# A change to a kernel

A Trainium2 kernel in raw Bass. Each change is traced through the code before it is run; then its result is given, and at the end why.

## The inputs

From the reference program:

~~~python
D_MODEL = 1024
BATCH = 1
SEQ = 512
DEPTH = 2
DEC_BATCH = 8
DEC_SEQ = 1
PAST_LEN = 1024
PAGE_SIZE = 128
F32 = jnp.float32
HEAD_DIM = 64
POOL_WINDOWS = (2, 4, 8, 16)
POOL_GROUPS = len(POOL_WINDOWS)
POOL_DIM = D_MODEL // 4
POOL_GROUP = POOL_DIM // POOL_GROUPS
POOL_BUF = max(POOL_WINDOWS) - 1
NSA_DIM = D_MODEL - POOL_DIM
NSA_HEADS = NSA_DIM // HEAD_DIM
NSA_KV_HEADS = 4
NSA_REP = NSA_HEADS // NSA_KV_HEADS
KV_DIM = NSA_KV_HEADS * HEAD_DIM
CMP_LEN = 32
CMP_STRIDE = 16
SLC_LEN = 64
SLC_TOP = 16
WINDOW = 512
QBLOCK = 128
IN_DIM_EVEN = POOL_DIM + NSA_DIM + 6 * KV_DIM + 3 * NSA_HEADS
RWKV_HEAD = 64
RWKV_HEADS = D_MODEL // RWKV_HEAD
DECAY_LORA = 64
AAA_LORA = 64
MV_LORA = 32
GATE_LORA = 128
LN_X_EPS = 64e-5
D_FF = 4 * D_MODEL
PLE_DIM = 256
RMS_EPS = 1e-6
N_EVEN = (DEPTH + 1) // 2
N_ODD = DEPTH // 2
NEG_INF = -1e30
SEL_BIG = 1e9
kernel_name = 'pool_nsa_rwkv7_hybrid_step'
~~~

The reference program's inputs, by name, type and shape:

~~~text
x_prompt: float32 [1, 512, 1024]
x_sample: float32 [8, 1, 1024]
cache_k: float32 [1, 80, 128, 2, 4, 64]
cache_v: float32 [1, 80, 128, 2, 4, 64]
page_table: int32 [8, 8]
state_win_k: float32 [1, 8, 512, 4, 64]
state_win_v: float32 [1, 8, 512, 4, 64]
state_pool: float32 [1, 8, 15, 256]
state_shift: float32 [1, 8, 1024]
state_wkv: float32 [1, 8, 16, 64, 64]
p_prompt: float32 [2, 1, 512, 256]
p_sample: float32 [2, 8, 1, 256]
norm_mix: float32 [2, 1024]
norm_mlp: float32 [2, 1024]
norm_ple: float32 [2, 1024]
mlp_w1: float32 [2, 1024, 4096]
mlp_w2: float32 [2, 4096, 1024]
ple_proj: float32 [2, 256, 1024]
ple_gate: float32 [2, 1024, 1024]
even_w_in: float32 [1, 1024, 2596]
even_w_out: float32 [1, 1024, 1024]
pool_w: float32 [1, 4, 64, 64]
pool_scale: float32 [1, 256]
q_gain: float32 [1, 64]
k_gain: float32 [1, 3, 64]
cmp_pe: float32 [1, 2, 32, 64]
cmp_w: float32 [1, 2, 32, 64, 64]
rwkv_mu: float32 [1, 6, 1024]
rwkv_wr: float32 [1, 1024, 1024]
rwkv_wk: float32 [1, 1024, 1024]
rwkv_wv: float32 [1, 1024, 1024]
rwkv_wo: float32 [1, 1024, 1024]
rwkv_w0: float32 [1, 1024]
rwkv_w1: float32 [1, 1024, 64]
rwkv_w2: float32 [1, 64, 1024]
rwkv_a0: float32 [1, 1024]
rwkv_a1: float32 [1, 1024, 64]
rwkv_a2: float32 [1, 64, 1024]
rwkv_v0: float32 [0, 1024]
rwkv_v1: float32 [0, 1024, 32]
rwkv_v2: float32 [0, 32, 1024]
rwkv_g1: float32 [1, 1024, 128]
rwkv_g2: float32 [1, 128, 1024]
rwkv_kk: float32 [1, 1024]
rwkv_ka: float32 [1, 1024]
rwkv_rk: float32 [1, 16, 64]
rwkv_lnw: float32 [1, 1024]
rwkv_lnb: float32 [1, 1024]
~~~

## The kernel

This version passes the check below. Parts that the changes do not touch are left out, as marked.

~~~python
import math
from contextlib import ExitStack
import numpy as np
# ... lines 4 to 9 stand in the diff
AX = mybir.AxisListType
D, SEQ, NS, PAST, PAGE = 1024, 512, 8, 1024, 128
T = SEQ + NS
HT = T // 2
KC = D // 128
# ... lines 15 to 17 left out
WIN = 512
# ... lines 19 to 21 left out
UW = 2048
RING = 4
FF = 4 * D
# ... lines 25 to 29 left out
V_MIX, V_MLP, V_PLE, V_MU = 0, 16, 32, 48
V_W0, V_A0, V_KK, V_KA, V_RK, V_LNW, V_LNB = (96 + 8 * i for i in range(7))
V_PS, V_QG, V_KG = 152, 154, 155
NV = 158
# ... lines 34 to 36 left out
TAIL = 16 + 16 + 4 + 1
U_R = U_T0 + TAIL
U_WO = U_R + 12
# ... lines 40 to 97 left out
def build(nc, a, o):
    with ExitStack() as top:
        sb = lambda ctx, name, shape, dt=F32: ctx.enter_context(nc.sbuf_tensor(name, shape, dt))
        sem = lambda name: top.enter_context(nc.semaphore(name))
        P = top.enter_context(nc.psum_tensor("P", [128, 8, 512], F32))
        h = sb(top, "h", [128, KC, T])
        vec = sb(top, "vec", [128, NV])
        ring = sb(top, "ring", [128, RING, UW])
# ... lines 106 to 108 left out
        rstd = sb(top, "rstd", [128, T])
        fixed_in = sem("fixed_in")
# ... lines 111 to 116 stand in the diff
        ssum_ready = sem("ssum_ready")
        rvar_ready = sem("rvar_ready")
        rstd_ready = sem("rstd_ready")
# ... lines 120 to 126 stand in the diff
                self.eng, self.sem, self.key = eng, s, key
                state.setdefault(key, 0)
# ... lines 129 to 132 left out
        halves = lambda ap: ap.rearrange("p (a b) -> p a b", a=2)
        def stream_weights(sp, upto):
# ... lines 135 to 141 stand in the diff
            first = state["tile"]
            n = first
            for g in range(0, len(units), per_group):
                n += 2 * times
                for u in units[g:g + per_group]:
# ... lines 147 to 181 stand in the diff
                for hf in range(2):
# ... lines 183 to 189 stand in the diff
            dve.wait_ge(rstd_ready, i + 1)
# ... lines 191 to 207 stand in the diff
                n2 = n1 + 1
# ... lines 209 to 261 stand in the diff
                Z = sb(c0, "Z", [128, 20, T])
                gates = sb(c0, "gates", [128, NQ + 1, 3 * HEADS])
# ... lines 264 to 267 left out
                KB = lambda b, gp: 8 + 2 * b + gp
                project_in(xn, Z, gates)
                pool_and_values(xn, Z, Vt, Vn)
                with ExitStack() as c1:
                    VCt = sb(c1, "VCt", [64, NS, 256])
                    compress_and_score(xn, Z, KCb, VCt, VCp, KB)
                    sample_attention(xn, gates, Vn, VCt)
# ... lines 275 to 297 stand in the diff
                zsq_ready = sem("zsq_ready")
# ... lines 299 to 302 left out
                units = list(range(U_IN, U_IN + 10))
                first = plan(units)
                i = state["norm"]
                state["norm"] += 1
# ... lines 307 to 313 stand in the diff
                        stream_weights(sp, U_IN + 10 + RING)
# ... lines 315 to 322 stand in the diff
                            n = 128 if t < NQ else NS
# ... lines 324 to 327 left out
                        for j in range(len(normed)):
# ... lines 329 to 331 left out
                            for hf in range(2):
                                mm = pe.matmul(P[:, 4 + 2 * (j % 2) + hf, 0:HT], headones[:, :],
                                               zsq[:, j % 2, hf * HT:(hf + 1) * HT], start=True, stop=True)
                            mm.then_inc(zss_ready, 1)
# ... lines 336 to 342 stand in the diff
                        act.wait_ge(logits_ready, 1)
# ... lines 344 to 346 left out
                        act.wait_ge(tile_free, last)
# ... lines 348 to 354 left out
                                   .then_inc(zsq_ready, 1)
# ... lines 356 to 362 stand in the diff
                                                   P[:, 4 + 2 * (j % 2):6 + 2 * (j % 2), 0:HT],
                                                   1.0 / HD, EPS, ALU.mult, ALU.add))
                            dve.reciprocal(zr[:, j % 2, :], zr[:, j % 2, :]).then_inc(zvar_ready, 1)
                            dve.wait_ge(zroot_ready, j + 1)
                            col = V_QG if j < 6 else V_KG + 1 + (j - 6) // 2
                            step(dve.scalar_tensor_tensor(out=Z[:, c, :], in0=Z[:, c, :], scalar=vec[:, col:col + 1],
                                                          in1=zr[:, j % 2, :], op0=ALU.mult, op1=ALU.mult))
        def pool_and_values(mix, Z, Vt, Vn):
            with ExitStack() as ctx:
# ... lines 372 to 386 left out
                landed = state["stage"]
                state["stores"] += 48
                W = (2, 4, 8, 16)
                with nc.Block(no_gpsimd_drain=True) as block:
                    @block.sync
                    def _(sp):
                        sp.dma_start(inv[:, :, :], a["invcnt"]).then_inc(stage_in, 16)
                        sp.dma_start(past[:, :, :, :], a["state_pool"]).then_inc(stage_in, 16)
                        sp.dma_start(pw[:, :, :], a["pool_w"]).then_inc(stage_in, 16)
                        sp.dma_start(o["kv"], Z[:, 8:20, :]).then_inc(stores, 16)
                        sp.dma_start(o["pool_p"], Z[:, 0:2, SEQ - 15:SEQ]).then_inc(stores, 16)
                        sp.wait_ge(rows_ready, 1)
                        sp.dma_start(o["pool_s"], newpast[:, :, :, :]).then_inc(stores, 16)
                        sp.wait_ge(stores, state["stores"])
# ... lines 401 to 422 left out
                    def _(act):
                        for b in range(2):
                            for gp in range(2):
                                act.wait_ge(turned, 2 * b + gp + 1)
                                act.activation(Vt[:, b, :, gp * 128:(gp + 1) * 128],
                                               P[:, 2 * b + gp, :].rearrange("p (t d) -> p t d", t=NQ),
                                               ACT.Copy).then_inc(vcopied, 1)
                        act.wait_ge(turned, 5)
                        act.activation(Vn[:, :, :], P[0:NS, 4, :].rearrange("p (b d) -> p b d", b=2),
                                       ACT.Copy).then_inc(vcopied, 1)
                    @block.vector
                    def _(dve):
# ... lines 435 to 441 left out
                        src = ext
                        for gi, w in enumerate(W):
                            dst = (wa, wb)[gi % 2]
# ... lines 445 to 449 left out
                            src = dst
# ... lines 451 to 629 left out
        def sample_attention(mix, gates, Vn, VCt):
            with ExitStack() as ctx:
                S = sb(ctx, "S", [128, NCOL])
# ... lines 633 to 780 left out
        def prompt_attention(mix, Z, gates, Vt, VCp, KCb, KB):
            with ExitStack() as ctx:
# ... lines 783 to 788 left out
                S = sb(ctx, "S_", [128, 3, 2, 512])
# ... lines 790 to 812 left out
                with nc.Block(no_gpsimd_drain=True) as block:
                    @block.sync
                    def _(sp):
                        sp.dma_start(cbias[:, :, :, :], a["cmpbias"]).then_inc(stage_in, 16)
                        sp.dma_start(cok[:, :, :, :], a["cmpok"]).then_inc(stage_in, 16)
                        sp.dma_start(dist[:, :], a["dist"]).then_inc(stage_in, 16)
                    @block.tensor
                    def _(pe):
# ... lines 821 to 860 left out
                        def values(u):
# ... lines 862 to 871 left out
                            for b in range(2):
                                for t in range(i + 1):
                                    pe.matmul(out, Vt[:, b, t, d], PT[:, u % 2, b, t * 128:t * 128 + 128],
                                              start=first, stop=False)
                                    first = False
# ... lines 877 to 909 left out
                    def _(dve):
# ... lines 911 to 934 left out
                        def copy_out(pair):
                            dve.wait_ge(o_done, 8 * (pair + 1))
                            dve.tensor_copy(mix[:, 2 + pair, 0:SEQ], P[:, 6 + pair % 2, :]).then_inc(o_copied, 1)
                        for u in range(NUN + 1):
# ... lines 939 to 953 left out
                            if u >= 1:
# ... lines 955 to 958 left out
                                sums = st[:, v % 3, 2:4]
# ... lines 960 to 968 left out
                                copy_out((u - 10) // 8)
                        copy_out(NUN // 8 - 1)
        def layer1():
            with ExitStack() as c0:
                R, K, V = (sb(c0, n, [128, KC, T]) for n in ("R", "K", "V"))
                tg = sb(c0, "tg", [128, T])
                tw = sb(c0, "tw", [64, T])
                ta = sb(c0, "ta", [64, T])
                mix_and_project(R, K, V, tw, ta, tg)
                L = sb(c0, "L", [128, KC, T])
                A = sb(c0, "A", [128, KC, T])
                N_ = sb(c0, "N_", [128, KC, T])
                rates(R, K, L, A, N_, tw, ta)
                chunks(R, K, V, L, A, N_)
                sample_state(R, K, V, L, A, N_)
                output(R, K, V, L, A, tg)
        def mix_and_project(R, K, V, tw, ta, tg):
# ... lines 986 to 1002 stand in the diff
                state["stage"] += 64
                landed = state["stage"]
                state["stores"] += 16
# ... lines 1006 to 1018 stand in the diff
                        for j in range(3):
                            w, _, n, _ = ORDER[j][1]
# ... lines 1021 to 1041 stand in the diff
                                   .then_inc(tile_free, 1)
                    @block.vector
                    def _(dve):
                        step = Chain(dve, dve_step, "dve")
                        norm_dve(dve, step, i, xn, V_MIX + KC)
                        dve.wait_ge(xn_ready, (i + 1) * KC)
                        dve.wait_ge(stage_in, landed)
# ... lines 1049 to 1066 stand in the diff
                a2 = sb(ctx, "a2", [64, D])
                sq = sb(ctx, "sq2", [128, 2, T])
# ... lines 1069 to 1075 left out
                landed = state["stage"]
                with nc.Block(no_gpsimd_drain=True) as block:
                    @block.sync
                    def _(sp):
                        sp.dma_start(w2[:, :], a["rwkv_w2"]).then_inc(stage_in, 16)
                        sp.dma_start(a2[:, :], a["rwkv_a2"]).then_inc(stage_in, 16)
                    @block.tensor
                    def _(pe):
                        pe.wait_ge(stage_in, landed)
# ... lines 1085 to 1102 left out
                    def _(act):
                        for n in range(2 * KC):
                            dst, col = ((L, V_W0), (A, V_A0))[n // KC]
                            m = n % KC
                            act.wait_ge(lo_done, n + 1)
                            act.activation(halves(dst[:, m, :]), P[:, 2 * (n % 2):2 * (n % 2) + 2, 0:HT], ACT.Sigmoid,
                                           bias=vec[:, col + m:col + m + 1]).then_inc(lo_free, 1)
# ... lines 1110 to 1140 left out
        def chunks(R, K, V, L, A, N_):
            with ExitStack() as ctx:
# ... lines 1143 to 1163 left out
                S = sb(ctx, "S1", [128, KC, CH])
# ... lines 1165 to 1176 left out
                    def _(sp):
                        for dst, src in ((tri[:, :], "tri"), (level[:, :, :], "level"), (ident2[:, :], "ident2"),
                                         (restart[:, :, :], "restart")):
                            sp.dma_start(dst, a[src]).then_inc(stage_in, 16)
                        sp.wait_ge(x_ready, NCH + 1)
                        sp.dma_start(o["wkv_p"], X[:, :, :]).then_inc(stores, 16)
                        sp.wait_ge(stores, state["stores"])
# ... lines 1184 to 1419 left out
        def sample_state(R, K, V, L, A, N_):
            with ExitStack() as ctx:
                ident2 = sb(ctx, "ident3", [128, 64])
                S = sb(ctx, "Ss", [128, NS, KC, HD])
# ... lines 1424 to 1437 left out
                    def _(sp):
                        sp.dma_start(ident2[:, :], a["ident2"]).then_inc(stage_in, 16)
                        sp.dma_start(S[:, :, :, :], a["state_wkv"]).then_inc(stage_in, 16)
                        stream_weights(sp, U_WO + RING)
                        sp.wait_ge(out_ready, 1)
                        sp.dma_start(o["wkv_s"], S[:, :, :, :]).then_inc(stores, 16)
                        sp.wait_ge(stores, state["stores"])
                    @block.tensor
                    def _(pe):
                        for v in range(VECS):
                            for s in range(NS):
                                n = NS * v + s
                                pe.wait_ge(dg_ready, n + 1)
                                if v:
                                    pe.wait_ge(spread_read, n - NS + 1)
                                pe.matmul(P[:, s, :], headones[:, :], dg[:, s, :, :].rearrange("p n j -> p (n j)"),
                                          start=True, stop=True).then_inc(spread, 1)
                    @block.scalar
                    def _(act):
                        act.activation(L[:, :, SEQ:T], L[:, :, SEQ:T], ACT.Exp).then_inc(dec_ready, 1)
# ... lines 1458 to 1496 left out
        def output(R, K, V, O, B, tg):
            with ExitStack() as ctx:
# ... lines 1499 to 1503 left out
                n_read = sem("n_read")
# ... lines 1505 to 1507 left out
                landed = state["stage"]
                with nc.Block(no_gpsimd_drain=True) as block:
                    @block.sync
                    def _(sp):
                        sp.dma_start(g2[:, :], a["rwkv_g2"]).then_inc(stage_in, 16)
                    @block.tensor
                    def _(pe):
                        pe.wait_ge(stage_in, landed)
                        for m in range(KC):
                            if m:
                                pe.wait_ge(n_read, m)
# ... lines 1519 to 1529 left out
                    def _(act):
                        for m in range(KC):
                            act.wait_ge(n_var, m + 1)
                            act.activation(rs[:, :], rs[:, :], ACT.Sqrt).then_inc(n_root, 1)
                    @block.vector
                    def _(dve):
                        step = Chain(dve, dve_step, "dve")
                        sums = lambda j: P[:, 2 * j:2 * j + 2, 0:HT]
                        col = lambda c, m: vec[:, c + m:c + m + 1]
                        for m in range(KC):
                            x = O[:, m, :]
                            step(dve.tensor_tensor(q[:, 1, :], R[:, m, :], K[:, m, :], ALU.mult))
                            dve.tensor_scalar(q[:, 1, :], q[:, 1, :], col(V_RK, m), None, ALU.mult).then_inc(n_ready, 1)
# ... lines 1543 to 1551 left out
                            step(dve.scalar_tensor_tensor(out=x, in0=x, scalar=col(V_LNW, m), in1=rs[:, :],
                                                          op0=ALU.mult, op1=ALU.mult))
                            step(dve.scalar_tensor_tensor(out=x, in0=x, scalar=col(V_LNB, m), in1=q[:, 1, :],
                                                          op0=ALU.add, op1=ALU.add))
                            dve.tensor_tensor(halves(x), halves(x), sums(2), ALU.mult).then_inc(n_read, 1)
                            dve.wait_ge(n_read, m + 1)
                add_product(O, list(range(U_WO, U_WO + 4)), "wo")
        with nc.Block(no_gpsimd_drain=True) as block:
            @block.sync
            def _(sp):
                sp.dma_start(h[:, :, :], a["x"]).then_inc(fixed_in, 16)
                sp.dma_start(vec[:, :], a["vec"]).then_inc(fixed_in, 16)
                sp.dma_start(ones[:, :], a["ones"]).then_inc(fixed_in, 16)
                sp.dma_start(ident[:, :], a["ident"]).then_inc(fixed_in, 16)
                sp.dma_start(headones[:, :], a["headones"]).then_inc(fixed_in, 16)
                stream_weights(sp, RING)
                sp.wait_ge(fixed_in, 80)
# ... lines 1569 to 1572 left out
        with nc.Block(no_gpsimd_drain=True) as block:
            @block.sync
            def _(sp):
                sp.dma_start(o["y"], h[:, :, :]).then_inc(stores, 16)
                state["stores"] += 16
                sp.wait_ge(stores, state["stores"])
def kernel(**inputs):
# ... lines 1580 to 1582 left out
    fm = lambda v: np.ascontiguousarray(v.reshape(v.shape[0], -1, 128).transpose(2, 1, 0))
    cols = lambda v: v.reshape(-1, 128).T
# ... lines 1585 to 1591 stand in the diff
    w_in = x["even_w_in"][0]
    wq = w_in[:, 256:1024].reshape(D, HEADS, HD)[:, order].reshape(D, 768)
# ... lines 1594 to 1596 left out
    units = [unit_in(w_big), unit_in(w_out)]
# ... lines 1598 to 1604 stand in the diff
    vec = np.concatenate(
# ... lines 1606 to 1617 left out
    ws = x["state_win_v"][0].reshape(NS, WIN // 128, 128, 256).transpose(0, 2, 1, 3)
# ... lines 1619 to 1671 left out
~~~

## The check

Each version is built for the chip and then run in the instruction-level simulator with its race detector on. The run must end, and the outputs must be finite and agree with the reference within bounds. A version can fail by a data race, a semaphore race, a deadlock, NaN or inf, wrong values, a read of memory that it has not written, or a refusal by the build. The simulator fills memory that was never written with NaN and refuses most reads of bytes that still belong to an earlier tile.

## Change 1, to the kernel above

~~~diff
--- before.py
+++ after.py
@@ -4,6 +4,7 @@
 import concourse.bass as bass
 from concourse import mybir
 F32 = mybir.dt.float32
+F32R = mybir.dt.float32r
 I32 = mybir.dt.int32
 ALU = mybir.AluOpType
 ACT = mybir.ActivationFunctionType
@@ -111,6 +112,10 @@
         stage_in = sem("stage_in")
         weight_in = [sem(f"weight_in{i}") for i in range(RING)]
         stores = sem("stores")
+        whead_ready = sem("whead_ready")
+        wsplit_ready = sem("wsplit_ready")
+        xhead_ready = sem("xhead_ready")
+        xsplit_ready = sem("xsplit_ready")
         tile_done = sem("tile_done")
         tile_free = sem("tile_free")
         sq_ready = sem("sq_ready")
@@ -120,7 +125,7 @@
         xn_ready = sem("xn_ready")
         dve_step = sem("dve_step")
         act_step = sem("act_step")
-        state = {"unit": 0, "tile": 0, "norm": 0, "stage": 0, "stores": 0}
+        state = {"split": 0, "unit": 0, "tile": 0, "norm": 0, "stage": 0, "stores": 0}
         last_tile_of = {}
         class Chain:
             def __init__(self, eng, s, key):
@@ -135,7 +140,7 @@
             upto = min(upto, NU)
             for u in range(state["unit"], upto):
                 if u >= RING:
-                    sp.wait_ge(tile_done, last_tile_of[u - RING])
+                    sp.wait_ge(wsplit_ready, u - RING + 1)
                 sp.dma_start(ring[:, u % RING, :], a["weights"][u]).then_inc(weight_in[u % RING], 16)
             state["unit"] = max(upto, state["unit"])
         def plan(units, per_group=1, times=1):
@@ -147,35 +152,60 @@
                     last_tile_of[u] = n
             state["tile"] = n
             return first
-        def dense(pe, first, units, rhs, nk=KC, cols=256, per_group=1, times=1, chunk_ready=None):
+        def dense(pe, first, units, ws, x, nk=KC, cols=256, per_group=1, times=1, chunk_ready=None):
+            xh, xl = x
             n = first
             for g in range(0, len(units), per_group):
                 for rep in range(times):
-                    if n - first >= 4 or n >= 4:
+                    if n >= 4:
                         pe.wait_ge(tile_free, n - 2)
                     for i, u in enumerate(units[g:g + per_group]):
-                        pe.wait_ge(weight_in[u % RING], 16 * (u // RING + 1))
+                        pe.wait_ge(wsplit_ready, u + 1)
                         for m in range(2):
                             for k in range(nk):
-                                if chunk_ready and m == 0:
+                                if chunk_ready and m == 0 and rep == 0:
                                     chunk_ready(i * nk + k)
-                                w = ring[:, u % RING, k * cols + (2 * rep + m) * 128:k * cols + (2 * rep + m + 1) * 128]
-                                for hf in range(2):
-                                    mm = pe.matmul(P[:, n // 2 % 2 * 4 + 2 * m + hf, 0:HT], w,
-                                                   rhs(i * nk + k)[:, hf * HT:(hf + 1) * HT],
-                                                   start=i == 0 and k == 0,
-                                                   stop=i == per_group - 1 and k == nk - 1)
+                                c = slice(k * cols + (2 * rep + m) * 128, k * cols + (2 * rep + m + 1) * 128)
+                                wh, wl = ws[:, u % 2, 0, c], ws[:, u % 2, 1, c]
+                                first_k, last_k = i == 0 and k == 0, i == per_group - 1 and k == nk - 1
+                                for w, xs in ((wh, xh), (wh, xl), (wl, xh)):
+                                    for hf in range(2):
+                                        mm = pe.matmul(P[:, n // 2 % 2 * 4 + 2 * m + hf, 0:HT], w,
+                                                       xs[:, i * nk + k, hf * HT:(hf + 1) * HT],
+                                                       start=first_k and w is wh and xs is xh,
+                                                       stop=last_k and w is wl)
                             if i == per_group - 1:
                                 mm.then_inc(tile_done, 1)
                     n += 2
+        def split_weights(pool, units, ws):
+            for j, u in enumerate(units):
+                pool.wait_ge(weight_in[u % RING], 16 * (u // RING + 1))
+                if j >= 2:
+                    pool.wait_ge(tile_done, last_tile_of[u - 2])
+                pool.tensor_copy(ws[:, u % 2, 0, :], ring[:, u % RING, :]).then_inc(whead_ready, 1)
+                pool.wait_ge(whead_ready, u + 1)
+                pool.tensor_tensor(ws[:, u % 2, 1, :], ring[:, u % RING, :], ws[:, u % 2, 0, :].bitcast(F32),
+                                   ALU.subtract).then_inc(wsplit_ready, 1)
+        def take_splits(n):
+            state["split"] += n
+            return state["split"] - n
+        def split_head(act, src, dst):
+            act.activation(dst, src, ACT.Copy).then_inc(xhead_ready, 1)
+        def split_rest(dve, n, src, xh, dst):
+            dve.wait_ge(xhead_ready, n + 1)
+            dve.tensor_tensor(dst, src, xh.bitcast(F32), ALU.subtract).then_inc(xsplit_ready, 1)
         def tile(n):
             b = n // 2 % 2 * 4 + n % 2 * 2
             return P[:, b:b + 2, 0:HT]
-        def norm_act(act, i, dst):
+        def norm_act(act, i, dst, halves_of=None):
             for k in range(KC):
                 act.activation(dst[:, k, :], h[:, k, :], ACT.Square).then_inc(sq_ready, 1)
             act.wait_ge(rvar_ready, i + 1)
             act.activation(rstd[:, :], rstd[:, :], ACT.Sqrt).then_inc(rstd_ready, 1)
+            if halves_of:
+                for k in range(KC):
+                    act.wait_ge(xn_ready, i * KC + k + 1)
+                    split_head(act, dst[:, k, :], halves_of[0][:, k, :])
         def norm_pe(pe, i, dst):
             for k in range(KC):
                 pe.wait_ge(sq_ready, i * KC + k + 1)
@@ -183,7 +213,7 @@
                     mm = pe.matmul(P[:, 6 + hf, 0:HT], ones[:, :], dst[:, k, hf * HT:(hf + 1) * HT],
                                    start=k == 0, stop=k == KC - 1)
             mm.then_inc(ssum_ready, 1)
-        def norm_dve(dve, step, i, dst, col):
+        def norm_dve(dve, step, i, dst, col, halves_of=None, n=0):
             dve.wait_ge(ssum_ready, i + 1)
             step(dve.tensor_scalar(halves(rstd[:, :]), P[:, 6:8, 0:HT], 1.0 / D, EPS, ALU.mult, ALU.add))
             dve.reciprocal(rstd[:, :], rstd[:, :]).then_inc(rvar_ready, 1)
@@ -191,17 +221,29 @@
             for k in range(KC):
                 dve.scalar_tensor_tensor(out=dst[:, k, :], in0=h[:, k, :], scalar=vec[:, col + k:col + k + 1],
                                          in1=rstd[:, :], op0=ALU.mult, op1=ALU.mult).then_inc(xn_ready, 1)
+                if halves_of and k >= 2:
+                    split_rest(dve, n + k - 2, dst[:, k - 2, :], halves_of[0][:, k - 2, :], halves_of[1][:, k - 2, :])
+            for k in range(KC - 2, KC):
+                if halves_of:
+                    split_rest(dve, n + k, dst[:, k, :], halves_of[0][:, k, :], halves_of[1][:, k, :])
         def tail(layer, u0):
+            HC = FF // 128 // 2
             with ExitStack() as ctx:
-                u = sb(ctx, f"u{layer}", [128, KC, T])
-                hid = sb(ctx, f"hid{layer}", [128, FF // 128, T])
-                pl = sb(ctx, f"pl{layer}", [128, 2, T])
-                hid_ready = sem(f"hid_ready{layer}")
+                ws = sb(ctx, f"ws_t{layer}", [128, 2, 2, UW], F32R)
+                u = [sb(ctx, f"u{n}{layer}", [128, KC, T], F32R) for n in "hl"]
+                hid = [sb(ctx, f"hid{n}{layer}", [128, HC, T], F32R) for n in "hl"]
+                full = sb(ctx, f"full{layer}", [128, KC, T])
+                act_ = sb(ctx, f"act{layer}", [128, 2, T])
+                sqr = sb(ctx, f"sqr{layer}", [128, 2, T])
+                pl, pls = full[:, 0:2, :], [x[:, 0:2, :] for x in hid]
+                sq_done = sem(f"hid_squared{layer}")
                 block = ctx.enter_context(nc.Block(no_gpsimd_drain=True))
-                up, down = list(range(u0, u0 + 16)), list(range(u0 + 16, u0 + 32))
+                halves_ = []
+                for b in range(2):
+                    up = list(range(u0 + 16 * b, u0 + 16 * b + 8))
+                    down = list(range(u0 + 16 * b + 8, u0 + 16 * b + 16))
+                    halves_.append((up, plan(up), down, plan(down, per_group=2)))
                 gate, proj = list(range(u0 + 32, u0 + 36)), [u0 + 36]
-                t_up = plan(up)
-                t_down = plan(down, per_group=4)
                 t_gate = plan(gate)
                 t_proj = plan(proj, times=4)
                 n1 = state["norm"]
@@ -209,53 +251,85 @@
                 state["norm"] += 2
                 state["stage"] += 16
                 landed = state["stage"]
+                x_1 = take_splits(KC)
+                x_hid = [take_splits(HC) for _ in range(2)]
+                x_pl = take_splits(2)
+                x_2 = take_splits(KC)
+                ready = lambda pe, n: (lambda k: pe.wait_ge(xsplit_ready, n + k + 1))
                 @block.sync
                 def _(sp):
-                    sp.dma_start(pl[:, :, :], a["p"][layer]).then_inc(stage_in, 16)
+                    stream_weights(sp, u0 + 16)
+                    sp.wait_ge(xsplit_ready, x_1 + KC)
+                    sp.dma_start(pl, a["p"][layer]).then_inc(stage_in, 16)
                     stream_weights(sp, u0 + TAIL + RING)
+                @block.gpsimd
+                def _(pool):
+                    split_weights(pool, range(u0, u0 + TAIL), ws)
                 @block.tensor
                 def _(pe):
-                    norm_pe(pe, n1, u)
-                    dense(pe, t_up, up, lambda k: u[:, k, :],
-                          chunk_ready=lambda k: pe.wait_ge(xn_ready, n1 * KC + k + 1))
-                    dense(pe, t_down, down, lambda k: hid[:, k, :], per_group=4,
-                          chunk_ready=lambda k: pe.wait_ge(hid_ready, k + 1))
+                    norm_pe(pe, n1, full)
+                    for b, (up, t_up, down, t_down) in enumerate(halves_):
+                        dense(pe, t_up, up, ws, u, chunk_ready=ready(pe, x_1))
+                        dense(pe, t_down, down, ws, hid, per_group=2, chunk_ready=ready(pe, x_hid[b]))
                     pe.wait_ge(tile_free, t_gate)
-                    norm_pe(pe, n2, u)
-                    dense(pe, t_gate, gate, lambda k: u[:, k, :],
-                          chunk_ready=lambda k: pe.wait_ge(xn_ready, n2 * KC + k + 1))
-                    pe.wait_ge(stage_in, landed)
-                    dense(pe, t_proj, proj, lambda k: pl[:, k, :], nk=2, cols=D, times=4)
+                    norm_pe(pe, n2, full)
+                    dense(pe, t_gate, gate, ws, u, chunk_ready=ready(pe, x_2))
+                    dense(pe, t_proj, proj, ws, pls, nk=2, cols=D, times=4, chunk_ready=ready(pe, x_pl))
                 @block.scalar
                 def _(act):
-                    norm_act(act, n1, u)
-                    for m in range(FF // 128):
-                        act.wait_ge(tile_done, t_up + m + 1)
-                        act.activation(halves(hid[:, m, :]), tile(t_up + m), ACT.Relu).then_inc(tile_free, 1)
+                    norm_act(act, n1, full, u)
+                    for b, (up, t_up, down, t_down) in enumerate(halves_):
+                        for m in range(HC + 1):
+                            if m < HC:
+                                if m >= 2 or b:
+                                    act.wait_ge(sq_done, HC * b + m - 1)
+                                act.wait_ge(tile_done, t_up + m + 1)
+                                act.activation(halves(act_[:, m % 2, :]), tile(t_up + m), ACT.Relu)\
+                                   .then_inc(tile_free, 1)
+                            if m:
+                                act.wait_ge(sq_done, HC * b + m)
+                                split_head(act, sqr[:, (m - 1) % 2, :], hid[0][:, m - 1, :])
+                        if b == 0:
+                            act.wait_ge(tile_done, t_down + KC)
+                    act.wait_ge(stage_in, landed)
                     act.wait_ge(tile_free, t_gate)
-                    norm_act(act, n2, u)
+                    for k in range(2):
+                        split_head(act, pl[:, k, :], pls[0][:, k, :])
+                    act.wait_ge(xsplit_ready, x_pl + 2)
+                    norm_act(act, n2, full, u)
+                    act.wait_ge(xsplit_ready, x_2 + KC)
                     for m in range(KC):
                         act.wait_ge(tile_done, t_gate + m + 1)
-                        act.activation(halves(hid[:, m, :]), tile(t_gate + m), ACT.Sigmoid).then_inc(tile_free, 1)
+                        act.activation(halves(full[:, m, :]), tile(t_gate + m), ACT.Sigmoid).then_inc(tile_free, 1)
                 @block.vector
                 def _(dve):
                     step = Chain(dve, dve_step, "dve")
-                    norm_dve(dve, step, n1, u, V_MLP + KC * layer)
-                    for m in range(FF // 128):
-                        dve.wait_ge(tile_free, t_up + m + 1)
-                        dve.tensor_tensor(hid[:, m, :], hid[:, m, :], hid[:, m, :], ALU.mult).then_inc(hid_ready, 1)
-                    for m in range(KC):
-                        dve.wait_ge(tile_done, t_down + m + 1)
-                        hv = halves(h[:, m, :])
-                        dve.tensor_tensor(hv, hv, tile(t_down + m), ALU.add).then_inc(tile_free, 1)
-                    norm_dve(dve, step, n2, u, V_PLE + KC * layer)
+                    norm_dve(dve, step, n1, full, V_MLP + KC * layer, u, x_1)
+                    for b, (up, t_up, down, t_down) in enumerate(halves_):
+                        for m in range(HC + 2):
+                            if m < HC:
+                                dve.wait_ge(tile_free, t_up + m + 1)
+                                if m >= 2:
+                                    dve.wait_ge(xsplit_ready, x_hid[b] + m - 1)
+                                dve.tensor_tensor(sqr[:, m % 2, :], act_[:, m % 2, :], act_[:, m % 2, :], ALU.mult)\
+                                   .then_inc(sq_done, 1)
+                            if m >= 1 and m <= HC:
+                                split_rest(dve, x_hid[b] + m - 1, sqr[:, (m - 1) % 2, :], hid[0][:, m - 1, :],
+                                           hid[1][:, m - 1, :])
+                        for m in range(KC):
+                            dve.wait_ge(tile_done, t_down + m + 1)
+                            hv = halves(h[:, m, :])
+                            dve.tensor_tensor(hv, hv, tile(t_down + m), ALU.add).then_inc(tile_free, 1)
+                    for k in range(2):
+                        split_rest(dve, x_pl + k, pl[:, k, :], pls[0][:, k, :], pls[1][:, k, :])
+                    norm_dve(dve, step, n2, full, V_PLE + KC * layer, u, x_2)
                     dve.wait_ge(tile_free, t_proj)
                     for m in range(KC):
                         dve.wait_ge(tile_done, t_proj + m + 1)
-                        gv = halves(hid[:, m, :])
+                        gv = halves(full[:, m, :])
                         dve.tensor_tensor(gv, gv, tile(t_proj + m), ALU.mult).then_inc(tile_free, 1)
                         dve.wait_ge(tile_free, t_proj + m + 1)
-                        step(dve.tensor_tensor(h[:, m, :], h[:, m, :], hid[:, m, :], ALU.add))
+                        step(dve.tensor_tensor(h[:, m, :], h[:, m, :], full[:, m, :], ALU.add))
         def layer0():
             with ExitStack() as c0:
                 xn = sb(c0, "xn0", [128, KC, T])
@@ -275,23 +349,38 @@
                 prompt_attention(xn, Z, gates, Vt, VCp, KCb, KB)
                 add_product(xn, list(range(U_OUT, U_OUT + 4)), "w_out")
         def add_product(x, units, name):
-            first = plan(units)
-            with nc.Block(no_gpsimd_drain=True) as block:
-                @block.sync
-                def _(sp):
-                    stream_weights(sp, units[-1] + 1 + RING)
-                @block.tensor
-                def _(pe):
-                    dense(pe, first, units, lambda k: x[:, k, :])
-                @block.vector
-                def _(dve):
-                    for m in range(KC):
-                        dve.wait_ge(tile_done, first + m + 1)
-                        hv = halves(h[:, m, :])
-                        dve.tensor_tensor(hv, hv, tile(first + m), ALU.add).then_inc(tile_free, 1)
+            with ExitStack() as ctx:
+                ws = sb(ctx, "ws_" + name, [128, 2, 2, UW], F32R)
+                xs = [sb(ctx, f"x{n}_{name}", [128, KC, T], F32R) for n in "hl"]
+                first = plan(units)
+                x0 = take_splits(KC)
+                with nc.Block(no_gpsimd_drain=True) as block:
+                    @block.sync
+                    def _(sp):
+                        stream_weights(sp, units[-1] + 1 + RING)
+                    @block.gpsimd
+                    def _(pool):
+                        split_weights(pool, units, ws)
+                    @block.tensor
+                    def _(pe):
+                        dense(pe, first, units, ws, xs, chunk_ready=lambda k: pe.wait_ge(xsplit_ready, x0 + k + 1))
+                    @block.scalar
+                    def _(act):
+                        for k in range(KC):
+                            split_head(act, x[:, k, :], xs[0][:, k, :])
+                    @block.vector
+                    def _(dve):
+                        for k in range(KC):
+                            split_rest(dve, x0 + k, x[:, k, :], xs[0][:, k, :], xs[1][:, k, :])
+                        for m in range(KC):
+                            dve.wait_ge(tile_done, first + m + 1)
+                            hv = halves(h[:, m, :])
+                            dve.tensor_tensor(hv, hv, tile(first + m), ALU.add).then_inc(tile_free, 1)
         def project_in(xn, Z, gates):
             with ExitStack() as ctx:
                 wgl = sb(ctx, "wgl", [128, KC, 3 * HEADS])
+                ws = sb(ctx, "ws_in", [128, 2, 2, UW], F32R)
+                xs = [sb(ctx, f"x{n}_in", [128, KC, T], F32R) for n in "hl"]
                 zsq = sb(ctx, "zsq", [128, 2, T])
                 zr = sb(ctx, "zr", [128, 2, T])
                 logits_ready = sem("logits_ready")
@@ -307,7 +396,11 @@
                 state["stage"] += 16
                 landed = state["stage"]
                 last = first + 20
+                x0 = take_splits(KC)
                 with nc.Block(no_gpsimd_drain=True) as block:
+                    @block.gpsimd
+                    def _(pool):
+                        split_weights(pool, units, ws)
                     @block.sync
                     def _(sp):
                         sp.dma_start(wgl[:, :, :], a["wgl"]).then_inc(stage_in, 16)
@@ -315,8 +408,7 @@
                     @block.tensor
                     def _(pe):
                         norm_pe(pe, i, xn)
-                        dense(pe, first, units, lambda k: xn[:, k, :],
-                              chunk_ready=lambda k: pe.wait_ge(xn_ready, i * KC + k + 1))
+                        dense(pe, first, units, ws, xs, chunk_ready=lambda k: pe.wait_ge(xsplit_ready, x0 + k + 1))
                         pe.wait_ge(stage_in, landed)
                         pe.wait_ge(tile_free, last)
                         for t in range(NQ + 1):
@@ -336,7 +428,7 @@
                     @block.scalar
                     def _(act):
                         step = Chain(act, act_step, "act")
-                        norm_act(act, i, xn)
+                        norm_act(act, i, xn, xs)
                         for m in range(20):
                             act.wait_ge(tile_done, first + m + 1)
                             act.activation(halves(Z[:, m, :]), tile(first + m), ACT.Copy).then_inc(tile_free, 1)
@@ -356,7 +448,7 @@
                     @block.vector
                     def _(dve):
                         step = Chain(dve, dve_step, "dve")
-                        norm_dve(dve, step, i, xn, V_MIX)
+                        norm_dve(dve, step, i, xn, V_MIX, xs, x0)
                         for j, c in enumerate(normed):
                             dve.wait_ge(zss_ready, j + 1)
                             step(dve.tensor_scalar(halves(zr[:, j % 2, :]),
@@ -986,17 +1078,20 @@
             with ExitStack() as ctx:
                 xn = sb(ctx, "xn1", [128, KC, T])
                 xx = sb(ctx, "xx", [128, KC, T])
-                xm = sb(ctx, "xm", [128, KC, T])
-                prev = sb(ctx, "prev", [128, KC, NS])
-                lw = sb(ctx, "lw", [128, KC, 64])
-                la = sb(ctx, "la", [128, KC, 64])
-                lg = sb(ctx, "lg", [128, KC, 128])
+                xf = V[:, 5:7, :]
+                xm = [sb(ctx, "xm" + n, [128, KC, T], F32R) for n in "hl"]
+                ws = sb(ctx, "ws_mix", [128, 2, 2, UW], F32R)
+                lw = [V[:, 0, k * 64:k * 64 + 64] for k in range(KC)]
+                la = [V[:, 1, k * 64:k * 64 + 64] for k in range(KC)]
+                lg = [V[:, 2 + k // 4, k % 4 * 128:k % 4 * 128 + 128] for k in range(KC)]
+                prev = V[:, 4, 0:KC * NS].rearrange("p (k s) -> p k s", k=KC)
                 mixed = sem("mixed")
-                low_done = sem("low_done")
                 low_free = sem("low_free")
+                low_used = sem("low_used")
                 normed = sem("normed")
                 ORDER = ((1, (lw, tw, 64, ACT.Tanh)), (4, (la, ta, 64, ACT.Copy)), (5, (lg, tg, 128, ACT.Sigmoid)),
                          (0, R), (2, K), (3, V))
+                x0 = take_splits(3 * KC)
                 firsts = [plan(list(range(U_R + 4 * j, U_R + 4 * j + 4))) for j in range(3)]
                 i = state["norm"]
                 state["norm"] += 1
@@ -1006,13 +1101,19 @@
                 with nc.Block(no_gpsimd_drain=True) as block:
                     @block.sync
                     def _(sp):
-                        for dst, src in ((prev, "state_shift"), (lw, "rwkv_w1"), (la, "rwkv_a1"), (lg, "rwkv_g1")):
-                            sp.dma_start(dst[:, :, :], a[src]).then_inc(stage_in, 16)
+                        for dst, src in ((prev, a["state_shift"]),
+                                         (V[:, 0, 0:512], a["rwkv_w1"].rearrange("p k c -> p (k c)")),
+                                         (V[:, 1, 0:512], a["rwkv_a1"].rearrange("p k c -> p (k c)")),
+                                         (V[:, 2:4, 0:512], a["rwkv_g1"].rearrange("p (b k) c -> p b (k c)", b=2))):
+                            sp.dma_start(dst, src).then_inc(stage_in, 16)
                         stream_weights(sp, U_WO)
                         sp.wait_ge(normed, 1)
                         sp.dma_start(o["shift"], xn[:, :, SEQ - 1:T]).then_inc(stores, 16)
                         stream_weights(sp, U_WO + 1)
                         sp.wait_ge(stores, state["stores"])
+                    @block.gpsimd
+                    def _(pool):
+                        split_weights(pool, range(U_R, U_WO), ws)
                     @block.tensor
                     def _(pe):
                         norm_pe(pe, i, xn)
@@ -1021,21 +1122,27 @@
                             for k in range(KC):
                                 pe.wait_ge(mixed, j * KC + k + 1)
                                 for hf in range(2):
-                                    mm = pe.matmul(P[0:n, 2 * j + hf, 0:HT], w[:, k, :],
-                                                   xm[:, k, hf * HT:(hf + 1) * HT], start=k == 0, stop=k == KC - 1)
-                            mm.then_inc(low_done, 1)
+                                    mm = pe.matmul(P[0:n, 2 * j + hf, 0:HT], w[k],
+                                                   xf[:, k % 2, hf * HT:(hf + 1) * HT], start=k == 0,
+                                                   stop=k == KC - 1)
+                                mm.then_inc(low_used, 1)
                         pe.wait_ge(low_free, 3)
                         for j in range(3):
-                            dense(pe, firsts[j], list(range(U_R + 4 * j, U_R + 4 * j + 4)), lambda k: xm[:, k, :],
-                                  chunk_ready=lambda k, j=j: pe.wait_ge(mixed, (3 + j) * KC + k + 1))
+                            dense(pe, firsts[j], list(range(U_R + 4 * j, U_R + 4 * j + 4)), ws, xm,
+                                  chunk_ready=lambda k, j=j: pe.wait_ge(xsplit_ready, x0 + j * KC + k + 1))
                     @block.scalar
                     def _(act):
                         norm_act(act, i, xn)
                         for j in range(3):
                             _, dst, n, f = ORDER[j][1]
-                            act.wait_ge(low_done, j + 1)
+                            act.wait_ge(low_used, KC * (j + 1))
                             act.activation(halves(dst[0:n, :]), P[0:n, 2 * j:2 * j + 2, 0:HT], f).then_inc(low_free, 1)
                         for j, dst in enumerate((R, K, V)):
+                            for k in range(KC):
+                                act.wait_ge(mixed, (3 + j) * KC + k + 1)
+                                if k == 0 and j:
+                                    act.wait_ge(tile_done, firsts[j])
+                                split_head(act, xf[:, k % 2, :], xm[0][:, k, :])
                             for m in range(KC):
                                 act.wait_ge(tile_done, firsts[j] + m + 1)
                                 act.activation(halves(dst[:, m, :]), tile(firsts[j] + m), ACT.Copy)\
@@ -1049,18 +1156,21 @@
                         dve.tensor_tensor(xx[:, :, 1:SEQ], xn[:, :, 0:SEQ - 1], xn[:, :, 1:SEQ], ALU.subtract)\
                            .then_inc(normed, 1)
                         dve.tensor_scalar(xx[:, :, 0:1], xn[:, :, 0:1], -1.0, None, ALU.mult)
-                        step(dve.tensor_tensor(xx[:, :, SEQ:T], prev[:, :, :], xn[:, :, SEQ:T], ALU.subtract))
+                        step(dve.tensor_tensor(xx[:, :, SEQ:T], prev, xn[:, :, SEQ:T], ALU.subtract))
                         dve.wait_ge(normed, 1)
                         for j, (mu, _) in enumerate(ORDER):
-                            if 1 <= j <= 3:
-                                dve.wait_ge(low_done, j)
-                            elif j > 3:
-                                dve.wait_ge(tile_done, firsts[j - 4] + KC)
                             for k in range(KC):
+                                n = j * KC + k
+                                if 2 <= n < 3 * KC + 2:
+                                    dve.wait_ge(low_used, n - 1)
                                 c = V_MU + KC * mu + k
-                                dve.scalar_tensor_tensor(out=xm[:, k, :], in0=xx[:, k, :], scalar=vec[:, c:c + 1],
+                                dve.scalar_tensor_tensor(out=xf[:, k % 2, :], in0=xx[:, k, :], scalar=vec[:, c:c + 1],
                                                          in1=xn[:, k, :], op0=ALU.mult, op1=ALU.add)\
                                    .then_inc(mixed, 1)
+                                if j >= 3:
+                                    if k == 0 and j > 3:
+                                        dve.wait_ge(tile_done, firsts[j - 3])
+                                    split_rest(dve, x0 + n - 3 * KC, xf[:, k % 2, :], xm[0][:, k, :], xm[1][:, k, :])
         def rates(R, K, L, A, N_, tw, ta):
             with ExitStack() as ctx:
                 w2 = sb(ctx, "w2", [64, D])
@@ -1585,7 +1695,7 @@
     def unit_in(w):
         return w.reshape(KC, 128, -1, 256).transpose(2, 1, 0, 3).reshape(-1, 128, UW)
     def unit_down(w):
-        return w.reshape(4, KC, 128, 4, 256).transpose(3, 0, 2, 1, 4).reshape(-1, 128, UW)
+        return w.reshape(2, 2, KC, 128, 4, 256).transpose(0, 4, 1, 3, 2, 5).reshape(2, 8, 128, UW)
     def unit_ple(w):
         return w.reshape(2, 128, D).transpose(1, 0, 2).reshape(1, 128, UW)
     order = [(2 * gp + g2) * REP + r for gp in range(2) for r in range(REP) for g2 in range(2)]
@@ -1598,7 +1708,8 @@
     for l in range(2):
         if l == 1:
             units += [unit_in(x[n][0]) for n in ("rwkv_wr", "rwkv_wk", "rwkv_wv", "rwkv_wo")]
-        units += [unit_in(x["mlp_w1"][l]), unit_down(x["mlp_w2"][l]), unit_in(x["ple_gate"][l]),
+        up, down = unit_in(x["mlp_w1"][l]).reshape(2, 8, 128, UW), unit_down(x["mlp_w2"][l])
+        units += [up[0], down[0], up[1], down[1], unit_in(x["ple_gate"][l]),
                   unit_ple(x["ple_proj"][l])]
     kg = x["k_gain"][0]
     two = lambda v: np.concatenate([v, v])[:, None]
~~~

### Trace

1. The hunks, in order.
 - F32R dtype; four semaphores whead_ready, wsplit_ready, xhead_ready, xsplit_ready; state["split"].
 - stream_weights: the ring slot is released by wsplit_ready, not tile_done.
 - dense: three products per k from ws (slot u % 2, head/rest) and x halves; guard `if n >= 4`.
 - split_weights (GpSimd), split_head (ScalarE), split_rest (VectorE).
 - norm_act, norm_dve: optional splitting.
 - tail: FF in two halves, new buffers full, act_, sqr, hid, u, ws; p loaded into full.
 - add_product, project_in: own ws, xs.
 - mix_and_project: low-rank weights and prev in V, xf in V[:,5:7], xm split, low_used replaces low_done.
 - host: unit_down and unit order.

2. Ring and ws. Unit u is loaded into slot u % 4 after wsplit_ready ≥ u-3, that is, unit u-4's subtract has completed; its tensor_copy precedes by whead_ready. Units are split in global order, so `whead_ready, u + 1` needs every unit once: project_in U_IN..+9, add_product U_OUT 4, tail 37, then U_R 12, U_WO 4, tail 37. ws slot u % 2 is refilled after tile_done ≥ last_tile_of[u-2] for j ≥ 2. For j < 2 in a fresh ws, the block is new. Does the prefetch at block start deadlock? project_in's sync streams to U_IN+10+RING: units up to U_IN+13 need wsplit_ready ≥ U_IN+10, met by that block. In tail the first stream to u0+16 needs wsplit u0+12, then waits x_1+KC, then the rest to u0+TAIL+RING: u0+40 needs u0+37. Closed.

3. Does sync in tail cycle? The wait `xsplit_ready, x_1 + KC` depends on norm and splits only, not weights. add_product streams to units[-1]+1+RING, needing wsplit units[-1]+1. mix_and_project streams U_WO (needs wsplit U_WO-4), then U_WO+1 needs U_WO-3. sample_state streams U_WO+RING, which needs wsplit ≥ U_WO: all of U_R's splits, done. No cycle.

4. last_tile_of with per_group. plan adds 2*times per group and gives n to each unit in it; for down per_group=2, units 0 and 1 of a group both get the group's end. split_weights for unit 2 of down waits for the group's end, which needs only units 0 and 1. Both are in ws slots 0 and 1. Fine: per_group=2 equals the slot count. tile_done counts: dense increments `mm.then_inc(tile_done, 1)` for each m when i == per_group-1, two per group. Proj: times=4, one unit, eight tiles. Matches.

5. Does GpSimd's tile_done release cover all reads of a unit? last_tile_of is the last tile and matmuls complete in program order, per the Trainium skill's tensor engine page. Yes.

6. dense's guard. Formerly `n - first >= 4 or n >= 4`; the first disjunct implies the second, so only n ≥ 4 counts. The wait is tile_free ≥ n-2, for both tiles n, n+1 on banks of n//2 % 2: previous users n-4, n-3, freed at count n-2. The tile_free increments come from one engine per phase. In tail, up tiles are freed by act, down tiles by dve. Up b=1 tiles freed by act: could act free an up tile before dve frees a down tile, mixing counts? `if b == 0: act.wait_ge(tile_done, t_down + KC)` gives down tiles done; the first up tile of b=1, n = t_up1, needs tile_free n-2, which counts 6 of 8 down frees. Act's first increment for m=0 could come when only 6 down frees have happened (tile_done t_up+1 reached after waiting on tile_free n-2). But with b=1, act also waits `sq_done, HC * b + m - 1`: m=0 gives 15, already met. So act's increment for up tile 0 can race dve's frees of down 6 and 7. The next dense pair n+2 waits tile_free ≥ n, met with dve 6 + act's up 0 and 1? The intended meaning is down 6,7 freed. Is act able to free up 1 before dve frees down 7? The wait could be met by different increments. Act at m=1 waits sq_done ≥ 16, met already by b=0 (16 squares). Act's relu m=1 writes act_[:,1], whose previous reader is square 15, done. So act can free up 0 and up 1 while dve has freed only down 0–5, as both need only PE. Then tile_free = t_up+... -2+2 = n, and PE starts n+2 into the banks of down 6,7 unordered with dve's reads.

7. Is that order truly absent? Numbers: t_up1 = t_down0+8 = N. PE for N waits tile_free ≥ N-2. Banks: N//2 % 2; down 6,7 are tiles N-2,N-1 in the other half, and tiles N+2,N+3 reuse it. Dve's additions of down 6 and 7 come directly after down 5; PE needs unit products for N,N+1, 8*3*2*2 matmuls, so in time dve will be ahead. But in order, nothing besides tile_free relates dve's read of N-1 to PE's write at N+2. Does act relate? act waits tile_done t_down+KC only. Also dve waits `tile_free, t_up + m + 1` before squaring act_; dve itself makes only eight down frees, so that count takes act's free of the tile too, and the value it squares is right.

8. Did the former code have the same mixture? The former up→down→gate: up tiles freed by act, down by dve; dve's square of up 31 precedes its down frees, and it waits tile_free t_up+32 first, so acts' frees precede dve's. Down→gate: `pe.wait_ge(tile_free, t_gate)` and `act.wait_ge(tile_free, t_gate)` close it. In the new code those two stay for gate, while the b=0 down → b=1 up crossing has only tile_done on act. The new b=0 up→down: dve's squaring waits tile_free t_up+16 before frees. The crossing alone is bare.

9. Does `chunk_ready` of b=1 help? It is ready(pe, x_1), met since norm. Does GpSimd's wait help? split_weights waits tile_done. Neither involves dve's down reads. Does hid's reuse? act's split_head of b=1 waits sq_done 16+m, which dve's square gives after the down adds, and act's m=1 iteration runs relu before `split_head` m-1, but in iteration m=1 only after iteration 0, which has no split. So relu 0 and relu 1 come before the first sq_done wait tied to b=1 (`HC*b + m` = 17 after relu 1). Exactly two frees escape, and exactly two suffice to satisfy tile_free ≥ N for N+2. Also the individual wait `dve.wait_ge(tile_free, t_up+1)` is after its own frees. So PE's wait for N (needed tile_free = (N+2)-2 = N) counts act's 2 + dve's 6, ambiguous.

10. Would a checker report it? The two increments come from ScalarE and VectorE on one semaphore with no order between dve's frees of N-2, N-1 and act's frees of N, N+1; PE's wait for N can be met by different increments. That is a semaphore race. The resulting PSUM hazard (bank written by PE while dve reads) is the data form.

11. Other shared semaphores. xsplit_ready is only dve; xhead only act; wsplit only GpSimd. Proj tiles: act frees gates, dve `wait_ge(tile_free, t_proj)` before. add_product → tail passes a block end.

12. Shared tiles elsewhere. project_in: act frees all. mix: act frees; xf overwritten: n ≥ 26 at k%2 after split_rest n-1's xhead wait for n-1; act's head n-1 had waited for `mixed` n-1, which dve issues after split_rest n-2; fine. V[:,5:7] is overwritten by j=2's act writes after all splits; lw read before. dst V write m=0 precedes? tile_done firsts[2]+1 needs xsplit all of j=2: closed. R and K outputs are elsewhere.

13. xm heads for j=1: act waits tile_done firsts[1], and it already waited firsts[0]+8. Low-rank xf reads by PE are released by low_used n-1. PSUM banks 2j+hf 0–5, norm 6–7, disjoint.

14. Operands. F32R matmuls: head written as F32R by GpSimd copy and by ScalarE, SBUF only, legal for GpSimd. pls in hid tiles as F32R. act.split of pl waits stage_in; pl in full loaded after xsplit x_1+KC, but does PE read full via norm_pe earlier? Ended before rvar. Space: tail per partition 32768+2*16640+2*33280+16640+2*4160 = 157568 bytes, plus h 16640, ring 32768, rstd 2080, vec 632, headones and others about 1.6 KiB: near 211300 against roughly 212992 usable. Adding: 157568+16640+32768+2080+632 = 209688; ones, ident, headones 512 each = 211224. Under about 212,800 by about 1,600 bytes. Fits on the named buffers.

15. Forecast: space and values hold on the printed lines; the tile_free crossing from the first down half to the second up half lets VectorE's and ScalarE's increments satisfy PE's wait interchangeably. That ambiguity holds whatever the timing, so the semaphore report should come before any actual collision.

Verdict before the run: it fails with a semaphore race (chance of passing: 22 in 100).

### Result

The version was refused by the build.

~~~text
AssertionError: ran out of SBUF while allocating tensor xh_wo (dt.float32r[128, 8, 520]); need 16640B, have 9984B (base=219360, top=229344)
  line 1076, in layer1: output(R, K, V, L, A, tg)
  line 1668, in output: add_product(O, list(range(U_WO, U_WO + 4)), "wo")
  line 354, in add_product: xs = [sb(ctx, f"x{n}_{name}", [128, KC, T], F32R) for n in "hl"]
  line 101, in <lambda>: sb = lambda ctx, name, shape, dt=F32: ctx.enter_context(nc.sbuf_tensor(name, shape, dt))
~~~

## Trying a fix

Step 14 totals only `tail`. In `output`, `xh_wo` needs 16640 bytes at base 219360; only 9984 remain below 229344. After `ws_wo`, both halves require 33280, a shortfall of 23296. The change's new buffers in `add_product` set it off: they are allocated while `output`'s context and six layer arrays are still open. `N_`, 16640 bytes, is last used by `sample_state`; `q` and `rs` hold at least 6240, and `g2` likely 4096, all dead before the product. Closing both lifetimes supplies about 26976 bytes; either one alone is not provably enough from the printed lines. Layer 0's product already allocated. The hidden `tile_free` crossing of steps 6 to 10 is also mended: ScalarE must wait for VectorE's eight down frees.

~~~diff
--- before.py
+++ after.py
@@ -291,5 +291,5 @@
                                 split_head(act, sqr[:, (m - 1) % 2, :], hid[0][:, m - 1, :])
                         if b == 0:
-                            act.wait_ge(tile_done, t_down + KC)
+                            act.wait_ge(tile_free, t_down + KC)
                     act.wait_ge(stage_in, landed)
                     act.wait_ge(tile_free, t_gate)
@@ -1070,8 +1070,9 @@
                 L = sb(c0, "L", [128, KC, T])
                 A = sb(c0, "A", [128, KC, T])
-                N_ = sb(c0, "N_", [128, KC, T])
-                rates(R, K, L, A, N_, tw, ta)
-                chunks(R, K, V, L, A, N_)
-                sample_state(R, K, V, L, A, N_)
+                with ExitStack() as c1:
+                    N_ = sb(c1, "N_", [128, KC, T])
+                    rates(R, K, L, A, N_, tw, ta)
+                    chunks(R, K, V, L, A, N_)
+                    sample_state(R, K, V, L, A, N_)
                 output(R, K, V, L, A, tg)
         def mix_and_project(R, K, V, tw, ta, tg):
@@ -1666,5 +1667,5 @@
                             dve.tensor_tensor(halves(x), halves(x), sums(2), ALU.mult).then_inc(n_read, 1)
                             dve.wait_ge(n_read, m + 1)
-                add_product(O, list(range(U_WO, U_WO + 4)), "wo")
+            add_product(O, list(range(U_WO, U_WO + 4)), "wo")
         with nc.Block(no_gpsimd_drain=True) as block:
             @block.sync
~~~

The product should end near 225664 bytes, below 229344, while `L` remains live. The freed arrays have no later use, and their phases end before the product's block. The new `tile_free` wait cannot close a cycle, since VectorE's down frees need no later ScalarE action, and it still implies that `hid` has been read. The remaining risk is another race or numerical fault which the allocation refusal hid, especially where left-out lines matter. Chance of passing: 73 in 100.

The patched version passed the check.

The run confirms that both `xs` halves fit and the check reports no race; the patched version was not run on a chip. The patch cures the fault for the check and keeps the split. `g2`'s 4096 bytes were a guess at a left-out line, and the exact peak is unconfirmed. ScalarE's early second-half frees are given up; no run tested either lifetime hunk or the wait alone.

## Why change 1 failed

The message supplies the limit: an allocation must fit below `top`. The `ctx.enter_context` in `sb` supplies the rest: a tensor keeps its bytes until the context that opened it closes, whether or not it is read again. Before the change, the final product added no SBUF tensors of its own, so calling `add_product` inside `output` cost no space. The build refuses the version before any instruction runs.

On a chip. The build refuses this version, so no program exists and nothing reaches a chip.

The trace in hindsight. Step 14's sum for `tail` is right, but it stopped there with "Fits on the named buffers". No step summed `add_product`, although step 1 listed its "own `ws`, `xs`".

The printed tensors live at that call in layer 1, with both halves, come to 224248 bytes before any constant or tensor of `output`'s own. That already exceeds the "roughly 212992 usable" of step 14. The message does not refute that limit: `base` and `top` are addresses, and it does not print where allocation begins.

Step 15's "space and values hold" is therefore false as to space. The verdict names the wrong failure, since the build came first.

The race of steps 6 to 10 follows from the printed lines: ScalarE's two increments are ordered neither after PE's wait for a count of N (the one before tile N+2) nor after VectorE's last two down frees, which that wait is meant to count. No run showed it. In the patched version, ScalarE waits for all eight down frees before freeing a tile of the second half.

To carry over. When a helper gains SBUF tensors, total the live tensors at every call site, including those held by the callers' open contexts, not only in the block that looks largest.
